# A change to a kernel

A Trainium2 kernel in Tile. Each change is traced through the code before it is run; then its result is given, and at the end why.

## The inputs

From the reference program:

~~~python
D_MODEL = 2048
BATCH = 1
SEQ = 128
DEPTH = 1
DEC_BATCH = 1
DEC_SEQ = 512
PAST_LEN = 128
GRID_W = 64
MIX_W = D_MODEL
GROUP_W = MIX_W // 4
POOL_WINDOWS = (2, 4, 8, 16)
POOL_CH = GROUP_W // len(POOL_WINDOWS)
LRU_W = GROUP_W
LRU_BLOCKS = 8
LRU_BLOCK_W = LRU_W // LRU_BLOCKS
LRU_CONV = 4
LRU_C = 8.0
CM_W = GROUP_W
CM_CONV = 31
NA_HEADS = 8
NA_HEAD_DIM = GROUP_W // NA_HEADS
NA_KH = 8
NA_KW = 16
Q_BLOCK = 128
D_FF = ((8 * D_MODEL // 3 + 255) // 256) * 256
N_MOD = 6
P_POOL = 0
P_LRU_X = P_POOL + GROUP_W
P_LRU_G = P_LRU_X + LRU_W
P_CM = P_LRU_G + LRU_W
P_QKV = P_CM + 2 * CM_W
D_IN = P_QKV + 3 * GROUP_W
EPS = 1e-6
NEG_INF = -1e30
kernel_name = 'hybrid_pool_lru_conv_natten_prefix_step'
~~~

The reference program's inputs, by name, type and shape:

~~~text
x_prompt: float32 [1, 128, 2048]
x_sample: float32 [1, 512, 2048]
cache_k: float32 [1, 1, 128, 8, 64]
cache_v: float32 [1, 1, 128, 8, 64]
state_lru: float32 [1, 1, 2, 512]
c: float32 [1, 2048]
c_ctx: float32 [2048]
w_ada: float32 [1, 2048, 12288]
b_ada: float32 [1, 12288]
g_pre_mix: float32 [1, 2048]
g_post_mix: float32 [1, 2048]
g_pre_ffn: float32 [1, 2048]
g_post_ffn: float32 [1, 2048]
w_in: float32 [1, 2048, 4096]
pool_w: float32 [1, 4, 128, 128]
pool_scale: float32 [1, 512]
lru_conv_w: float32 [1, 4, 512]
lru_conv_b: float32 [1, 512]
lru_gate_w: float32 [1, 2, 2, 8, 64, 64]
lru_gate_b: float32 [1, 2, 2, 512]
lru_lambda: float32 [1, 2, 512]
cm_dw_w: float32 [1, 31, 512]
cm_dw_b: float32 [1, 512]
cm_ln_g: float32 [1, 512]
cm_ln_b: float32 [1, 512]
cm_pw_w: float32 [1, 512, 512]
cm_pw_b: float32 [1, 512]
na_rpb: float32 [1, 8, 15, 31]
w_out: float32 [1, 2048, 2048]
ffn_w1: float32 [1, 2048, 5632]
ffn_w3: float32 [1, 2048, 5632]
ffn_w2: float32 [1, 5632, 2048]
~~~

## The kernel

This version passes the check below. Parts that the changes do not touch are left out, as marked.

~~~python
from contextlib import ExitStack
import concourse.bass as bass
import concourse.tile as tile
from concourse import mybir
from concourse._compat import with_exitstack
F32 = mybir.dt.float32
F32R = mybir.dt.float32r
AF = mybir.ActivationFunctionType
ALU = mybir.AluOpType
AX = mybir.AxisListType
P = 128
D = 2048
TP = 128
TS = 512
T = TP + TS
NT = T // P
KD = D // P
KH = 4
NFF = 44
TH = T // 2
KP = KD // 2
CHUNKS = (8, 8, 8, 8, 8, 4)
NC = len(CHUNKS)
XA = 384
EPS = 1e-6
GW = 64
WINDOWS = (2, 4, 8, 16)
SEQS = ((0, TP), (TP, TS))
V_GPM, V_GPF, V_PS, V_LCW, V_LCB, V_LGB, V_LAM, V_H0 = 0, 16, 32, 36, 52, 56, 72, 80
V_DWW, V_DWB, V_LNG, V_LNB, V_PWB, V_BADA = 88, 212, 216, 220, 224, 228
NV = 228 + 96
def f32(ap):
    return ap.bitcast(F32)
class Stream:
    def __init__(self, nc, pools, part_pools):
        self.nc, self.pools, self.part_pools = nc, pools, part_pools
        self.items, self.pieces = [], []
        self.loaded = self.cut = self.at = 0
        self.ahead = 0
        self.out = {k: 0 for k in pools}
        self.part_out = [0] * len(part_pools)
        self.raw, self.parts = {}, {}
    def add(self, src, dims, split, where="raw"):
        j = len(self.items)
        self.items.append((src, dims, split, where))
        self.pieces += [(j, 0), (j, 1)] if split else [(j, None)]
    @staticmethod
    def size(dims):
        n = 1
        for x in dims:
            n *= x
        return n
    def view(self, t, dims):
        v = t[:, 0:self.size(dims)]
        if len(dims) == 2:
            v = v.rearrange("p (a b) -> p a b", a=dims[0])
        if len(dims) == 3:
            v = v.rearrange("p (a b c) -> p a b c", a=dims[0], b=dims[1])
        return v
    def load(self):
        while self.loaded < len(self.items):
            src, dims, split, where = self.items[self.loaded]
            pool, most = self.pools[where]
            if self.out[where] >= most:
                return
            t = pool().tile([P, 1024], F32, tag="raw", name=f"raw{self.loaded}")
            self.nc.sync.dma_start(out=self.view(t, dims), in_=src)
            self.raw[self.loaded] = t
            self.out[where] += 1
            self.loaded += 1
    def cut_ahead(self, upto):
        while self.cut <= upto and self.cut < len(self.pieces):
            j, half = self.pieces[self.cut]
            if j >= self.loaded:
                return
            src, dims, split, where = self.items[j]
            if split:
                free = [i for i, (pool, most) in enumerate(self.part_pools) if self.part_out[i] < most]
                if not free:
                    return
                i = free[0]
                pool = self.part_pools[i][0]()
                n = self.size(dims) // 2
                t = self.raw[j][:, half * n:half * n + n]
                hi = pool.tile([P, 512], F32R, tag="hi", name=f"hi{self.cut}")
                lo = pool.tile([P, 512], F32R, tag="lo", name=f"lo{self.cut}")
                self.nc.scalar.copy(hi[:, 0:n], t)
                self.nc.vector.tensor_tensor(out=lo[:, 0:n], in0=t, in1=f32(hi[:, 0:n]), op=ALU.subtract)
                self.parts[self.cut] = (hi, lo, i)
                self.part_out[i] += 1
                if half:
                    self.raw.pop(j)
                    self.out[where] -= 1
            self.cut += 1
# ... lines 95 to 107 left out
        j, half = self.pieces[i]
        src, dims, split, where = self.items[j]
# ... lines 110 to 115 left out
def backbone(ctx: ExitStack, tc: tile.TileContext, a, outs):
    nc = tc.nc
    y_all, o_k, o_v, o_st = outs
    pool = lambda name, bufs=1, **kw: ctx.enter_context(tc.tile_pool(name=name, bufs=bufs, **kw))
# ... lines 120 to 122 left out
    rawp = wctx.enter_context(tc.tile_pool(name="rawp", bufs=4))
    partp = wctx.enter_context(tc.tile_pool(name="partp", bufs=4))
    rowp = wctx.enter_context(tc.tile_pool(name="rowp", bufs=2))
    wsctx, ractx = ExitStack(), ExitStack()
    wslots = wsctx.enter_context(tc.tile_pool(name="wslots", bufs=8, side="right"))
    rap = ractx.enter_context(tc.tile_pool(name="rap", bufs=1, side="right"))
    ps = pool("ps", 8, space=bass.MemoryType.PSUM)
    dram = pool("dram", 1, space=bass.MemoryType.DRAM)
    def bank(name):
        return ps.tile([P, 512], F32, tag="b", name=name)
    def mm(out, lhsT, rhs, start, stop):
        nc.tensor.matmul(out=out, lhsT=lhsT, rhs=rhs, start=start, stop=stop)
    vec = const.tile([P, NV], F32, name="vec")
    cst = const.tile([P, P + 96], F32, name="cst")
    ident = cst[:, 0:P]
    ones = const.tile([P, 1], F32, name="ones")
    eps = const.tile([P, 1], F32, name="eps")
    cs = const.tile([P, KD, 32], F32, name="cs")
    S1 = const.tile([P, KD, 2], F32, name="S1")
    H1 = const.tile([P, KD, 2], F32, name="H1")
    S2 = const.tile([P, KD, 2], F32, name="S2")
    H2 = const.tile([P, KD, 2], F32, name="H2")
    gm1 = const.tile([P, 512], F32, name="gm1")
    gm2 = const.tile([P, 512], F32, name="gm2")
    lc = const.tile([P, 2, 8], F32, name="lc")
    sm = const.tile([P, 8, 8], F32, name="sm")
    ssq = const.tile([P, NT, 8], F32, name="ssq")
    mask = cst[:, P:P + 96].rearrange("p (t j) -> p t j", t=3)
    HALF = (slice(0, XA), slice(XA, T))
    RG = [[(rap.tile([P, 4, XA], F32R, name=f"RA{w}{k}") if h == 0 else
            wslots.tile([P, 4, T - XA], F32R, tag="w", name=f"RB{w}{k}")) for k in range(KD // 4)]
# ... lines 154 to 157 left out
    def split_r(k, t):
        for h, s in enumerate(HALF):
            nc.scalar.copy(Rh[k][h], t[:, s])
    def low_r(k, t):
        for h, s in enumerate(HALF):
            nc.vector.tensor_tensor(out=Rl[k][h], in0=t[:, s], in1=f32(Rh[k][h]), op=ALU.subtract)
    pools = {"row": rowp}
    def scope(name, bufs=1, **kw):
        c = ExitStack()
        return c.enter_context(tc.tile_pool(name=name, bufs=bufs, **kw)), c
    def small(name):
        return smallp.tile([P, 1], F32, tag="r", name=name, bufs=12)
    def rsqrt_steps(r, v, t):
        nc.scalar.activation(out=r, in_=v, func=AF.Sqrt)
        nc.vector.reciprocal(out=r, in_=r)
        yield
        nc.vector.tensor_tensor(out=t, in0=v, in1=r, op=ALU.mult)
        nc.vector.tensor_tensor(out=t, in0=t, in1=r, op=ALU.mult)
        yield
        nc.vector.tensor_scalar(out=t, in0=t, scalar1=-0.5, scalar2=1.5, op0=ALU.mult, op1=ALU.add)
        nc.vector.tensor_tensor(out=r, in0=r, in1=t, op=ALU.mult)
    def rsqrt(r, v, t):
        for _ in rsqrt_steps(r, v, t):
            pass
    def token_sum(b, src, first, last):
        for t in range(NT):
            mm(b[:, t:t + 1], src[:, t * P:(t + 1) * P], ones, first, last)
    def spread(v, name):
        bs = [bank(name + "a"), bank(name + "b")]
        for t in range(NT):
            b, c = (bs[0], t) if t < 3 else (bs[1], t - 3)
            mm(b[:, c * P:(c + 1) * P], v[:, t:t + 1].to_broadcast([P, P]), ident, True, True)
        return bs
    ud = dram.tile([32, P, T], F32, name="ud")
    x2d = dram.tile([NT, P, D], F32, name="x2d")
    gd = dram.tile([2, 2, D], F32, name="gd")
    ed = dram.tile([2, P, 2, TH], F32, name="ed")
    ggd = dram.tile([NFF // 2, P, 2, T], F32, name="ggd")
    more = {"n": 0}
    class Count:
        def __init__(self, key):
            self.key = key
        def __gt__(self, n):
            return more[self.key] > n
    st = Stream(nc, {"raw": (lambda: rawp, 4), "ada": (lambda: pools["ada"], 5)},
                [(lambda: partp, 4), (lambda: pools["part"], Count("n"))])
    w_in, w_out, w1, w3, w2 = a["w_in"], a["w_out"], a["w1"], a["w3"], a["w2"]
    def ada_item(m0, sub, k):
        return (a["w_mod"][m0 // 3, sub, k], (2, 512), False, "ada" if m0 == 0 else "raw")
    def gate_item(m, half, k):
        return (a["w_gate"][m // 3, half, k], (4, 256), False)
    order = []
    for i in range(4):
# ... lines 211 to 219 left out
    N_KEPT = 8
    first_order = [order[n][2] for n in range(31, -1, -1)]
    def step(items, emit):
        for it in items:
            st.add(*it)
        return emit
    def add(pairs):
        return [step(items, emit) for items, emit in pairs]
    def merge(main, side, upto=None):
        upto = upto or len(main)
        out, j = [], 0
        for i, m in enumerate(main):
            out.append(m)
            e = min(len(side), (len(side) * (i + 1) + upto - 1) // upto)
            out += side[j:e]
            j = e
        return out + side[j:]
    fillers = []
    def advance(n=1):
        for _ in range(n):
            for f in list(fillers):
                try:
                    next(f)
                except StopIteration:
                    fillers.remove(f)
    def drain():
        while fillers:
            advance()
    acc_bank = {}
    def ada_steps(m0, sub, dS, dH, vg, then=None):
        def one(k):
            def emit():
                g = st.take()
                if k == 0:
                    acc_bank[m0, sub] = bank(f"ada{m0}_{sub}")
                b = acc_bank[m0, sub]
                for j in range(4):
                    mm(b[32 * j:32 * j + 32, 0:256], cs[:, k, :],
                       g[:, j // 2, 256 * (j % 2):256 * (j % 2) + 256], k == 0, k == KD - 1)
                if k == KD - 1:
                    fillers.append(ada_end(m0, sub, dS, dH, vg, then))
            return [ada_item(m0, sub, k)], emit
        return [one(k) for k in range(KD)]
    def ada_end(m0, sub, dS, dH, vg, then):
        b = acc_bank.pop((m0, sub))
        t = pools["row"].tile([P, 512], F32, tag="row", name=f"am{m0}_{sub}")
# ... lines 266 to 287 left out
    def gate_steps(m, dst, row):
        def one(k, half):
            cc = slice(half * 256, half * 256 + 256)
            def emit():
                if k == 0:
                    acc_bank[m] = bank(f"gate{m}_{half}")
                if k == KD - 4:
                    rws = [pools["row"].tile([P, 512], F32, tag="row", name=f"row{m}_{half}_{i}", bufs=2) for i in range(2)]
                    for i in range(2):
                        nc.gpsimd.dma_start(out=rws[i][:, cc], in_=a["rows"][row, i, :, cc])
                    acc_bank[m, "rows"] = rws
                b = acc_bank[m]
                g = st.take()
                for q in range(4):
                    mm(b[32 * q:32 * q + 32, 0:256], cs[:, k, :], g[:, q, :], k == 0, k == KD - 1)
                if k == KD - 1:
                    b = acc_bank.pop(m)
                    rws = acc_bank.pop((m, "rows"))
                    nc.vector.tensor_tensor(out=dst[:, cc], in0=b[:, 0:256], in1=rws[0][:, cc], op=ALU.add)
                    nc.vector.tensor_tensor(out=dst[:, cc], in0=dst[:, cc], in1=rws[1][:, cc], op=ALU.mult)
                    if half:
                        for cond in range(2):
                            nc.gpsimd.dma_start(out=gd[row, cond].rearrange("(q x) -> q x", q=4),
                                                in_=dst[cond:P:32, :])
            return [gate_item(m, half, k)], emit
        return [one(k, half) for half in range(2) for k in range(KD)]
# ... lines 314 to 316 left out
    def gemm_b(b0, b1, hi, lo, ks, first, last):
        for kk, k in enumerate(ks):
            s0, s1 = first and kk == 0, last and kk == len(ks) - 1
            for w, r, x, y in ((hi, Rh, s0, False), (hi, Rl, False, False), (lo, Rh, False, s1)):
                if b0 is not None:
                    mm(b0[:, 0:XA], w[:, kk, :], r[k][0], x, y)
                if b1 is not None:
                    mm(b1[:, 0:T - XA], w[:, kk, :], r[k][1], x, y)
    def sb(name):
        return pools["s"].tile([P, T], F32, tag="s", name=name)
    def part_load(n):
        if n >= N_KEPT and n < 32:
            f = order[n][2]
            t = sb(f"u{f}")
            nc.sync.dma_start(out=t, in_=ud[f])
            parts[f] = t
# ... lines 333 to 348 left out
        def both():
            emit(0)
            emit(1)
# ... lines 352 to 388 left out
    def put_y(k, b0, b1, func, bias, scale):
        tmp = sb(f"y{k}")
        for h, (b, s) in enumerate(((b0, HALF[0]), (b1, HALF[1]))):
            n = s.stop - s.start
            kw = {} if bias is None else {"bias": bias}
            nc.scalar.activation(out=Rh[k][h], in_=b[:, 0:n], func=func, scale=scale, **kw)
            nc.scalar.activation(out=tmp[:, s], in_=b[:, 0:n], func=func, scale=scale, **kw)
        low_r(k, tmp)
    def put_f32(k, t):
        split_r(k, t)
        low_r(k, t)
    Y_CM, Y_POOL, Y_ATT, Y_LRU = 0, 4, 8, 12
    row_of = {Y_POOL: 0, Y_LRU: 4, Y_CM: 8, Y_ATT: 12}
    y_att, y_lru = {}, {}
    def attention():
        raws, combs, vtoks, kvps = {}, {}, {}, {}
        def load_raw(hp):
            r_ = sb(f"rpb{hp}")[:, 0:512].rearrange("p (e x) -> p e x", e=2)
            nc.gpsimd.dma_start(out=r_, in_=a["rpb"][:, 2 * hp:2 * hp + 2, :])
            raws[hp] = r_
        def pre(hp):
            r_ = raws.pop(hp)
            comb = pools["x"].tile([P, 3, 512], F32, tag="comb", name=f"comb{hp}")
# ... lines 412 to 430 left out
            vtok = pools["x"].tile([P, 8, P], F32, tag="vtok", name=f"vtok{hp}", bufs=2)
            kvp = pools["x"].tile([P, 2, P], F32, tag="kvp", name=f"kvp{hp}", bufs=2)
# ... lines 433 to 448 left out
        def cols(t):
            return (0, 24) if t == 0 else (16 * t - 8, 24 if t == 3 else 32)
        def score(hp, t):
# ... lines 452 to 464 left out
            prs = [pools["x"].tile([P, 384], F32, tag="pr", name=f"pr{hp}_{t}_{e}", bufs=2) for e in range(2)]
            s4s = [pools["x"].tile([P, 4], F32, tag="s4", name=f"s4{hp}_{t}_{e}", bufs=6) for e in range(2)]
# ... lines 467 to 498 left out
        def turn(hp, t, prs):
            res = []
            for e in range(2):
                pr = prs[e]
                pb = bank(f"pt{hp}_{t}_{e}")
                pt = pools["x"].tile([P, 384], F32, tag="ptt", name=f"ptt{hp}_{t}_{e}", bufs=2)
# ... lines 505 to 567 left out
    def conv():
        for i in range(4):
# ... lines 570 to 576 left out
            side = pools["x"].tile([P, T], F32, tag="side", name=f"side{i}", bufs=2)
# ... lines 578 to 581 left out
            for n, d in enumerate([d for d in range(-15, 16) if d]):
                for s0, m in SEQS:
# ... lines 584 to 588 left out
                    else:
                        t = pools["x"].tile([P, TS], F32, tag="tap", name=f"tap{i}_{n}_{s0}", bufs=4)
# ... lines 591 to 601 left out
    def conformer_end():
        pw = pools["x"].tile([P, 4, 512], F32, tag="pw", name="pw")
# ... lines 604 to 640 left out
        for _ in range(2):
# ... lines 642 to 673 left out
        def mix_(g):
            o = outs_.pop(g)
            bs = [bank(f"pl{g}a"), bank(f"pl{g}b")]
            for h, s in enumerate(HALF):
                mm(bs[h][:, 0:s.stop - s.start], pwt[:, g, :], o[:, s], True, True)
            put_y(Y_POOL + g, bs[0], bs[1], AF.Copy, None, vec[:, V_PS + g:V_PS + g + 1])
# ... lines 680 to 689 left out
    def lru():
        x_ = pools["x"]
        xb, hf, gws, ri, ms_ = {}, {}, {}, {}, {}
        def load_gw(d):
            for g in range(2):
                gw = sb(f"gw{d}{g}")[:, 0:512].rearrange("p (i c) -> p i c", i=4)
                nc.gpsimd.dma_start(out=gw, in_=a["gate_w"][:, 8 * d + 4 * g:8 * d + 4 * g + 4, :])
                gws[d, g] = gw
        def gates(d, i):
            for g in range(2):
                idx = (d * 2 + g) * 4 + i
                bs = [bank(f"lg{idx}a"), bank(f"lg{idx}b")]
                for h, s in enumerate(HALF):
                    mm(bs[h][:, 0:s.stop - s.start], gws[d, g][:, i, :], xb[i][:, s], True, True)
                o = x_.tile([P, T], F32, tag="l", name=f"lr{idx}", bufs=8)
                for h, s in enumerate(HALF):
                    nc.scalar.activation(out=o[:, s], in_=bs[h][:, 0:s.stop - s.start], func=AF.Sigmoid,
                                         bias=vec[:, V_LGB + idx:V_LGB + idx + 1])
                ri[i, g] = o
        def decays(d, i):
            c = d * 4 + i
            m_ = sb(f"lm{c}")
            nc.scalar.activation(out=m_, in_=ri[i, 0], func=AF.Tanh, scale=lc[:, 1, c:c + 1])
            nc.scalar.activation(out=ri[i, 0], in_=ri[i, 0], func=AF.Exp, scale=lc[:, 0, c:c + 1])
            nc.gpsimd.tensor_tensor(out=ri[i, 1], in0=ri[i, 1], in1=xb[i], op=ALU.mult)
            if d == 1:
                xb.pop(i)
            ms_[i] = m_
# ... lines 718 to 785 left out
    def mixers():
        pools["x"], c = scope("mixp")
        yield from conv()
        yield from conformer_end()
        c.close()
        pools["x"], c = scope("lrup")
        yield from lru()
        c.close()
        pools["x"], c = scope("attp")
        yield from attention()
        c.close()
# ... lines 797 to 814 left out
    def h_low(k):
        low_r(k, xt[k])
        xt[k] = None
    def h_make(k):
        t = xt[k]
        for cond, s in ((0, slice(0, TP)), (1, slice(TP, T))):
            nc.vector.tensor_scalar(out=t[:, s], in0=t[:, s], scalar1=S1[:, k, cond:cond + 1],
                                    scalar2=H1[:, k, cond:cond + 1], op0=ALU.mult, op1=ALU.add)
        split_r(k, t)
        if k % 4:
            h_low(k - 1)
        if k % 4 == 3:
            h_low(k)
    def norms():
        for k in range(4, KD):
            nc.vector.tensor_tensor(out=xt[k], in0=xt[k], in1=rs1, op=ALU.mult)
            if k % 2:
                yield
# ... lines 833 to 846 left out
    def wout_step(n, gi, ts):
        y0, kg = kgroups[gi]
        def emit():
# ... lines 850 to 852 left out
            if gi == 5 and 0 in ts:
                gbank["G"] = pools["y"].tile([P, 512], F32, tag="g0", name=f"g0_{n}")
                gate_rows(0, 0, gbank["G"], slice(n * 512, n * 512 + 512))
            for kk in range(2):
# ... lines 857 to 859 left out
                for t in ts:
# ... lines 861 to 863 left out
                    if s1:
                        b = wbank.pop(t)
                        cc = slice(n * 512, n * 512 + 512)
                        if t not in mix:
                            mix[t] = pools["y" if t < 2 else "x"].tile([P, D], F32, tag="mix", name=f"mix{t}",
                                                                       bufs=2 if t < 2 else 3)
                        jk = pools["x"].tile([P, 512], F32, tag="tm", name=f"jk{n}_{t}", bufs=3)
                        nc.scalar.activation(out=jk, in_=b, func=AF.Square, accum_out=ssq[:, t, n:n + 1])
                        g = gbank.pop("G") if t == 0 else gbank[1][:, cc]
                        nc.vector.tensor_tensor(out=mix[t][:, cc], in0=b, in1=g, op=ALU.mult)
                advance()
        return [(w_out[kg, n], (2, 512), True)], emit
    p_wo = [add([wout_step(0, gi, range(NT)) for gi in range(8)])]
    p_wo.append(add(merge([wout_step(1, gi, range(NT)) for gi in range(8)], later[:16])))
    p_wo.append(add(merge([wout_step(n, gi, (0, 1, 2)) for n in (2, 3) for gi in range(8)], later[16:])))
    p_wo.append(add([wout_step(n, gi, (3, 4)) for n in (2, 3) for gi in range(8)]))
    NP = 7
    ch, cl = [None] * NP, [None] * NP
    A = {}
    units = [(p, wh) for p in range(NFF // 2) for wh in range(2)]
    raw, half, held, cs_, bk = {}, {}, {}, {}, {}
    room = [[lambda: wslots, 0], [lambda: pools["w"], 0]]
    def slot(name, dt=F32):
        for i, r in enumerate(room):
            if r[1] > 0:
                r[1] -= 1
                return r[0]().tile([P, KP, P], dt, tag="w", name=name), i
        raise AssertionError("no slot for " + name)
    def give(got):
        room[got[1]][1] += 1
    def left():
        return sum(r[1] for r in room)
    EARLY = 4
    steps = [(u_, i) for i in range(2) for u_ in range(EARLY)]
    steps += [(u_, i) for u_ in range(len(units)) for i in range(2 if u_ < EARLY else 0, NP)]
    B11, B21, B12, B22 = (0, 0), (1, 0), (0, 1), (1, 1)
    loads = [(u_, kf, True) for kf in (B11, B21) for u_ in range(EARLY)]
    loads += [(u_, kf, False) for u_ in range(len(units)) for kf in (B11, B21, B12, B22)]
    at = {"load": 0}
    def load_weights(spare, until=None):
        while at["load"] < len(loads) and left() > spare and until not in raw:
            u_, kf, early = loads[at["load"]]
            p, wh = units[u_]
            got = slot(f"B{kf[0] + 1}{kf[1] + 1}_{wh}_{p}_{int(early)}")
            nc.sync.dma_start(out=got[0], in_=(w1 if wh == 0 else w3)[p, kf[0], kf[1]])
            raw[u_, kf, early] = got
            at["load"] += 1
    def block(u_, kf, early=False):
        if (u_, kf, early) not in raw:
            load_weights(0, (u_, kf, early))
        return raw[u_, kf, early]
    def minus(out, x, y):
        nc.vector.tensor_tensor(out=out[0], in0=x[0], in1=y[0], op=ALU.subtract)
    def weight_sum(s):
        u_, i = steps[s]
        early = u_ < EARLY and i < 2
        keep = False
        if i == 0:
            t, keep = block(u_, B11, early), not early
        elif i == 1:
            t, keep = block(u_, B21, early), not early
        elif i == 2:
            b22 = block(u_, B22)
# ... lines 927 to 945 left out
        half[s] = (t, keep, hi)
    def weight_low(s):
        t, keep, hi = half.pop(s)
        u_, i = steps[s]
        lo = slot(f"lo{i}_{u_}", F32R)
        nc.vector.tensor_tensor(out=lo[0], in0=t[0], in1=f32(hi[0]), op=ALU.subtract)
        if not keep:
            give(t)
        held[s] = (hi, lo)
    def product(s):
        u_, i = steps[s]
        hi, lo = held.pop(s)
        b = bk[s] = bank(f"m{i}_{u_}")
        o = b[:, 0:TH]
        for j in range(KP):
            mm(o, hi[0][:, j, :], ch[i][:, j, :], j == 0, False)
            mm(o, hi[0][:, j, :], cl[i][:, j, :], False, False)
        for j in range(KP):
            mm(o, lo[0][:, j, :], ch[i][:, j, :], False, j == KP - 1)
        give(lo)
        give(hi)
    def gather(s):
        u_, i = steps[s]
        p, wh = units[u_]
        c = cs_[wh]
        if 2 <= u_ < EARLY and i < 2:
            c11, c12 = c[:, 0, TH:T], c[:, 1, TH:T]
        else:
            c11, c12 = c[:, 0, 0:TH], c[:, 1, 0:TH]
        c21, c22 = c[:, 0, TH:T], c[:, 1, TH:T]
        second = c[:, :, TH:T]
        b = bk.pop(s)[:, 0:TH]
        both = b.rearrange("p (o t) -> p o t", o=1).to_broadcast([P, 2, TH])
        def plus(o, x):
            nc.vector.tensor_tensor(out=o, in0=x, in1=o, op=ALU.add)
        if i == 0:
            nc.scalar.copy(c11, b)
            nc.scalar.copy(c12, b)
        elif i == 1:
            plus(c11, b)
            if 2 <= u_ < EARLY:
                nc.gpsimd.dma_start(out=ed[wh], in_=second)
        elif i == 2:
            if 2 <= u_ < EARLY:
                nc.gpsimd.dma_start(out=c[:, :, 0:TH], in_=ed[wh])
            nc.vector.scalar_tensor_tensor(out=c21, in0=b, scalar=-1.0, in1=c12, op0=ALU.mult, op1=ALU.add)
        elif i == 3:
            plus(c12, b)
            nc.scalar.copy(c22, c12)
        elif i == 4:
            plus(second, both)
        elif i == 5:
            plus(c[:, 1, :].rearrange("p (o t) -> p o t", o=2), both)
            plus(c21, b)
        else:
            plus(c12, b)
            if wh == 0:
                nc.scalar.activation(out=c, in_=c, func=AF.Silu)
            else:
                nc.vector.tensor_tensor(out=c, in0=c, in1=cs_[0], op=ALU.mult)
                nc.gpsimd.dma_start(out=ggd[p], in_=c)
    def token_slot(name, dt=F32R, where=None):
        return pools[where or "c"].tile([P, KP, TH], dt, tag="c", name=name)
    QS = [slice(2 * q, 2 * q + 2) for q in range(4)]
    def token_parts(i, src, before=None):
        for q in range(5):
            if q < 4:
                if before is not None:
                    before(q)
                nc.scalar.copy(ch[i][:, QS[q], :], src(q))
            if q:
                nc.vector.tensor_tensor(out=cl[i][:, QS[q - 1], :], in0=src(q - 1), in1=f32(ch[i])[:, QS[q - 1], :],
                                        op=ALU.subtract)
            if q % 2:
                yield
    def token_op(out, x, y, op):
        return lambda q: nc.vector.tensor_tensor(out=out[:, QS[q], :], in0=x[:, QS[q], :], in1=y[:, QS[q], :], op=op)
    def token_sums(i):
        a11, a12, a21, a22 = (A.get(k) for k in ((0, 0), (0, 1), (1, 0), (1, 1)))
        if i == 6:
            s4 = [slot(f"s4_{q}") for q in range(4)]
            v = [g[0].rearrange("p a b -> p (a b)")[:, 0:2 * TH].rearrange("p (a b) -> p a b", a=2) for g in s4]
            for q in range(4):
                nc.vector.tensor_tensor(out=v[q], in0=a12[:, QS[q], :], in1=a22[:, QS[q], :], op=ALU.subtract)
            ch[i], cl[i] = token_slot("ch6", where="c1"), token_slot("cl6", where="c2")
            for _ in token_parts(i, lambda q: v[q]):
                pass
            for g in s4:
                give(g)
            return
        src, before = {2: (a22, None), 3: (a22, token_op(a22, a21, a22, ALU.add)),
                       4: (a21, token_op(a21, a11, a21, ALU.subtract)),
                       5: (a22, token_op(a22, a22, a11, ALU.subtract))}[i]
        w = ("c2", "c1") if i == 5 else ("c3", "c3")
        if i == 5:
            for q in range(4):
                before(q)
            before = None
        ch[i], cl[i] = token_slot(f"ch{i}", where=w[0]), token_slot(f"cl{i}", where=w[1])
        for _ in token_parts(i, lambda q: src[:, QS[q], :], before):
            pass
    gh, gl, acc, late, gated = {}, {}, {}, [], {}
    F0 = [sum(CHUNKS[:c]) for c in range(NC)]
    def g_load(p):
        if p < NFF // 2:
            r = pools["x"].tile([P, 2, T], F32, tag="graw", name=f"graw{p}", bufs=2)
            nc.gpsimd.dma_start(out=r, in_=ggd[p])
            gh["raw", p] = r
    def g_split(p):
        r = gh.pop(("raw", p))
        for e in range(2):
            f = 2 * p + e
            gh[f] = pools["g"].tile([P, T], F32R, tag="gh", name=f"gh{f}")
            gl[f] = pools["g"].tile([P, T], F32R, tag="gl", name=f"gl{f}")
            nc.scalar.copy(gh[f], r[:, e, :])
            nc.vector.tensor_tensor(out=gl[f], in0=r[:, e, :], in1=f32(gh[f]), op=ALU.subtract)
    def ff2_step(c, n, kg):
        cc = slice(n * 512, n * 512 + 512)
        cf = CHUNKS[c]
        last = c == NC - 1
        by_tile = last and n >= 2
        def evac(t, n):
            b = wbank.pop(t)
            cc = slice(n * 512, n * 512 + 512)
            if c == 0:
                if t not in acc:
                    acc[t] = pools["x"].tile([P, D], F32, tag="acc", name=f"acc{t}", bufs=5)
                nc.scalar.copy(acc[t][:, cc], b)
            else:
                nc.vector.tensor_tensor(out=acc[t][:, cc], in0=b, in1=acc[t][:, cc], op=ALU.add)
            if last:
                jk = pools["x"].tile([P, 512], F32, tag="jk", name=f"jf{n}_{t}")
                nc.scalar.activation(out=jk, in_=acc[t][:, cc], func=AF.Square, accum_out=ssq[:, t, n:n + 1])
                g = G2[:, 0 if t == 0 else 1, cc]
                if n < 2:
                    (nc.gpsimd if n else nc.vector).tensor_tensor(out=acc[t][:, cc], in0=acc[t][:, cc], in1=g, op=ALU.mult)
                else:
                    gated[t, n] = tailp.tile([P, 512], F32, tag="gt", name=f"gt{n}_{t}", bufs=4)
                    (nc.gpsimd if n == 2 else nc.vector).tensor_tensor(out=gated[t, n], in0=acc[t][:, cc], in1=g, op=ALU.mult)
                if n == 3:
                    final(t)
        def part(t, kk, hi, lo):
            tt = slice(t * P, (t + 1) * P)
            f = F0[c] + kk
            mm(wbank[t], gh[f][:, tt], hi[:, 0, :], kk == 0, False)
            mm(wbank[t], gh[f][:, tt], lo[:, 0, :], False, False)
            mm(wbank[t], gl[f][:, tt], hi[:, 0, :], False, kk == cf - 1)
        def emit():
            for h in range(2):
                kk = 2 * kg + h
                if by_tile:
                    late.append(st2.take(hold=len(late)))
                    continue
                hi, lo = st2.take()
                for t in range(NT):
                    if kk == 0:
                        wbank[t] = bank(f"f2_{c}_{n}_{t}")
                    part(t, kk, hi, lo)
                    if kk == cf - 1:
                        evac(t, n)
                advance(1)
            if len(late) == 8:
                for t in range(NT):
                    for i in range(8):
                        if i % 4 == 0:
                            wbank[t] = bank(f"f2l_{i}_{t}")
                        part(t, i % 4, *late[i])
                        if i % 4 == 3:
                            evac(t, 2 + i // 4)
        return [(w2[F0[c] // 2 + kg, n], (2, 512), True)], emit
    def final(t):
        e, v, rs, w = small(f"ef{t}"), small(f"vf{t}"), small(f"rf{t}"), small(f"wf{t}")
        nc.vector.tensor_reduce(out=e, in_=ssq[:, t, 0:3], axis=AX.X, op=ALU.add)
        nc.vector.tensor_scalar(out=e, in0=e, scalar1=1.0 / D, scalar2=EPS, op0=ALU.mult, op1=ALU.add)
        nc.vector.tensor_scalar(out=v, in0=ssq[:, t, 3:4], scalar1=1.0 / D, scalar2=e,
                                op0=ALU.mult, op1=ALU.add)
        rsqrt(rs, v, w)
        for n in (2, 3, 0, 1):
            cc = slice(n * 512, n * 512 + 512)
            o = acc[t][:, cc]
            if n == 0 or (n == 1 and t < NT - 1):
                nc.scalar.activation(out=o, in_=o, func=AF.Copy, scale=rs)
                nc.gpsimd.tensor_tensor(out=o, in0=o, in1=x2s[t][:, cc], op=ALU.add)
            else:
                nc.vector.scalar_tensor_tensor(out=o, in0=gated.pop((t, n)) if n >= 2 else o, scalar=rs,
                                               in1=x2s[t][:, cc], op0=ALU.mult, op1=ALU.add)
            if n % 2:
                cw = slice((n - 1) * 512, (n + 1) * 512)
                nc.sync.dma_start(out=y_all[t * P:(t + 1) * P, cw], in_=acc[t][:, cw])
    def rms_scale(t, n, name, at=0):
        v, r, w = small("v" + name), small("r" + name), small("w" + name)
        nc.vector.tensor_reduce(out=v, in_=ssq[:, t, at:at + n], axis=AX.X, op=ALU.add)
        nc.vector.tensor_scalar(out=v, in0=v, scalar1=1.0 / D, scalar2=EPS, op0=ALU.mult, op1=ALU.add)
        rsqrt(r, v, w)
        return r
    def gate_rows(row, cond, to, cols=slice(0, D)):
        nc.gpsimd.dma_start(out=to, in_=gd[row, cond:cond + 1, cols].to_broadcast([P, cols.stop - cols.start]))
    def run(lst):
        for e in lst:
            e()
    def decay():
        lam = vec[:, V_LAM:V_LAM + 8]
        z, s_, q_, p_, m_ = (sm[:, i, :] for i in range(5))
# ... lines 1149 to 1194 left out
    st.ahead = 12
# ... lines 1196 to 1220 left out
    G = pools["y"].tile([P, D], F32, tag="G", name="G")
# ... lines 1222 to 1226 left out
    def x_load(t, n):
        if t < NT:
            x = pools["x"].tile([P, 512], F32, tag="xt", name=f"xm{t}_{n}", bufs=4)
            nc.gpsimd.dma_start(out=x, in_=a["x"][t * P:(t + 1) * P, n * 512:(n + 1) * 512])
            x_next[t, n] = x
    def chain_a(t):
        xp = pools["x"]
        rs = rms_scale(t, 4, f"m{t}")
        for n in range(4):
            cc = slice(n * 512, n * 512 + 512)
            nc.vector.scalar_tensor_tensor(out=mix[t][:, cc], in0=mix[t][:, cc], scalar=rs, in1=x_next.pop((t, n)),
                                           op0=ALU.mult, op1=ALU.add)
            x_load(t + 1, n)
            if n == 1:
                yield
        nc.gpsimd.dma_start(out=x2d[t], in_=mix[t])
        for n in range(4):
            cc = slice(n * 512, n * 512 + 512)
            jk = xp.tile([P, 512], F32, tag="tm", name=f"jm{n}_{t}", bufs=3)
            nc.scalar.activation(out=jk, in_=mix[t][:, cc], func=AF.Square, accum_out=ssq[:, t, 4 + n:5 + n])
        yield
        r2 = rms_scale(t, 4, f"n{t}", 4)
        dg = xp.tile([P, P], F32, tag="dg", name=f"dg{t}", bufs=4)
        nc.vector.tensor_scalar(out=dg, in0=ident, scalar1=r2, scalar2=None, op0=ALU.mult)
        dgs[t] = dg
        yield
    def chain_b(t, h=None):
        cond = 0 if t == 0 else 1
        dg = dgs[t]
        halves = [x for x in range(2) if t * P < (x + 1) * TH and (t + 1) * P > x * TH]
        h = halves[0] if h is None else h
        lo_, hi_ = max(t * P, h * TH), min((t + 1) * P, (h + 1) * TH)
        n = hi_ - lo_
        for kq in range(4):
            b = bank(f"tp{t}_{h}_{kq}")
            for j in range(4):
                k = 4 * kq + j
                mm(b[:, j * P:j * P + n], mix[t][:, k * P:(k + 1) * P], dg[:, lo_ - t * P:hi_ - t * P], True, True)
            for j in range(4):
                k = 4 * kq + j
                o = A[h, k % 2][:, k // 2, lo_ - h * TH:hi_ - h * TH]
                if j % 2:
                    nc.vector.tensor_scalar(out=o, in0=b[:, j * P:j * P + n], scalar1=S2[:, k, cond:cond + 1],
                                            scalar2=H2[:, k, cond:cond + 1], op0=ALU.mult, op1=ALU.add)
                else:
                    nc.scalar.activation(out=o, in_=b[:, j * P:j * P + n], func=AF.Identity,
                                         scale=S2[:, k, cond:cond + 1], bias=H2[:, k, cond:cond + 1])
            yield
    def idle(n):
        for _ in range(n):
            yield
    def one_by_one(*gens):
        for g in gens:
            yield from g
# ... lines 1281 to 1286 left out
    A[0, 0], A[0, 1] = (token_slot(f"a1{k + 1}", F32, "c1") for k in range(2))
    ch[0], cl[0] = token_slot("ch0", where="c1"), token_slot("cl0", where="c1")
    fillers.append(one_by_one(chain_a(0), chain_a(1), chain_b(0), chain_a(2), chain_b(1), idle(1), chain_b(2, 0),
                              token_parts(0, lambda q: A[0, 0][:, QS[q], :])))
    for idx, e in enumerate(p_wo[3]):
        e()
        if idx in (9, 11, 13, 15):
            room[0][1] += 2
        if idx == 9:
            load_weights(0)
        if idx == 12:
            weight_sum(0)
            weight_low(0)
        if idx == 14:
            weight_sum(1)
            weight_low(1)
            load_weights(0)
    drain()
    part_ctx.close()
    y_ctx.close()
    pools["c2"], c2_ctx = scope("c2", 5, side="right")
    A[1, 0], A[1, 1] = (token_slot(f"a2{k + 1}", F32, "c2") for k in range(2))
    ch[1], cl[1] = token_slot("ch1", where="c2"), token_slot("cl1", where="c2")
    ct_ = pools["c2"].tile([P, 2, 2, T], F32, tag="c", name="cs")
    cs_[0], cs_[1] = ct_[:, 0], ct_[:, 1]
    fillers.append(one_by_one(chain_a(3), chain_a(4), token_parts(1, lambda q: A[0, 1][:, QS[q], :]),
                              chain_b(2, 1), chain_b(3), chain_b(4)))
    n = len(steps)
    def up(s_):
        if s_ + 2 < n:
            u_, i = steps[s_ + 2]
            if ch[i] is None:
                token_sums(i)
            weight_sum(s_ + 2)
        if s_:
            gather(s_ - 1)
        if s_ + 2 < n:
            weight_low(s_ + 2)
        product(s_)
    for s_ in range(n):
        if s_ == 6:
            drain()
            x_ctx.close()
            wctx.close()
            pools["c3"], c3_ctx = scope("c3", 6)
            pools["w"], w_ctx = scope("wp", 3)
            room[1][1] = 3
            load_weights(4)
        up(s_)
        load_weights(2 if s_ < 6 else 4 if s_ < NP * EARLY else 3)
        if s_ < 6:
            advance(4)
    gather(n - 1)
    w_ctx.close()
    c3_ctx.close()
    c2_ctx.close()
    c1_ctx.close()
    wsctx.close()
    raw2, raw2_ctx = scope("raw2", 4)
    part2, part2_ctx = scope("part2", 4)
    pools["x"], f_ctx = scope("fp")
    pools["g"], g_ctx = scope("gp", 16, side="right")
    st2 = Stream(nc, {"raw": (lambda: raw2, 4)}, [(lambda: part2, 4), (lambda: pools["part"], Count("n"))])
    st = st2
    pools["row"] = pools["x"]
    g2 = gate_steps(5, gm2, 1)
    ff = []
    for c in range(NC):
        lst = [ff2_step(c, n, kg) for n in range(4) for kg in range(CHUNKS[c] // 2)]
        ff.append(add(merge(lst, g2[16 * (c - 1):16 * c]) if c in (1, 2) else lst))
    st2.ahead = 4
    st2.load()
    more["n"] = 0
    g_load(0)
    g_load(1)
    for p in range(CHUNKS[0] // 2):
        g_split(p)
        g_load(p + 2)
    for c in range(NC - 1):
        todo = list(range(F0[c + 1] // 2, (F0[c + 1] + CHUNKS[c + 1]) // 2)) if c + 1 < NC - 1 else []
        for i, e in enumerate(ff[c]):
            e()
            if todo and i % 3 == 2:
                p = todo.pop(0)
                g_split(p)
                g_load(p + 2)
        for f in range(F0[c], F0[c] + CHUNKS[c]):
            gh.pop(f), gl.pop(f)
    g_ctx.close()
    pools["g"], g_ctx = scope("gq", 4)
    for p in range(F0[NC - 1] // 2, NFF // 2):
        g_split(p)
        g_load(p + 2)
    tailp, t_ctx = scope("tailp", side="right")
    G2 = tailp.tile([P, 2, D], F32, name="G2")
    for cond in range(2):
        gate_rows(1, cond, G2[:, cond, :])
    x2s = []
    for t in range(NT):
        x = tailp.tile([P, D], F32, name=f"x2_{t}")
        nc.gpsimd.dma_start(out=x, in_=x2d[t])
        x2s.append(x)
    pools["part"], part_ctx = scope("partx2", 4, side="right")
    more["n"] = 4
    run(ff[NC - 1])
    more["n"] = 0
    part_ctx.close()
    t_ctx.close()
    g_ctx.close()
    f_ctx.close()
    part2_ctx.close()
    raw2_ctx.close()
    ms.__exit__(None, None, None)
_IN_ORDER = (
    [3, 2, 1, 0] + [x + i for i in range(3, -1, -1) for x in (28, 24, 20)]
    + [x + i for i in range(3, -1, -1) for x in (8, 4)] + [x + i for i in range(3, -1, -1) for x in (16, 12)]
)
_CONST = {}
def _constants():
    import numpy as np
    if not _CONST:
        m = np.full((8, 16, 3, 32), -1e30, np.float32)
        for ty, t in enumerate((0, 1, 3)):
            for cl in range(16):
                s = min(max(16 * t + cl - 8, 0), 48) - (16 * t - 8)
                m[:, cl, ty, s:s + 16] = 0.0
        _CONST["cst"] = np.concatenate([np.eye(128, dtype=np.float32), m.reshape(128, 96)], axis=1)
# ... lines 1414 to 1421 left out
def _layout(x):
    import numpy as np
    A = {k: np.asarray(v) for k, v in x.items()}
# ... lines 1425 to 1469 left out
def kernel(**inputs):
# ... lines 1471 to 1475 left out
    for name, v in _layout(inputs).items():
        v = _np.ascontiguousarray(v)
        arrays[f"in_{name}_dram"] = v
        args[name] = nc.dram_tensor(f"in_{name}_dram", v.shape, mybir.dt.from_np(v.dtype), kind="ExternalInput").ap()
    outs = []
    for i, shape in enumerate(((T, D), (TP, 512), (TP, 512), (2, 512))):
        outs.append(nc.dram_tensor(f"out_{i}_dram", shape, F32, kind="ExternalOutput").ap())
# ... lines 1483 to 1489 left out
~~~

## The check

Each version is built for the chip and then run in the instruction-level simulator with its race detector on. The run must end, and the outputs must be finite and agree with the reference within bounds. A version can fail by a data race, a semaphore race, a deadlock, NaN or inf, wrong values, a read of memory that it has not written, or a refusal by the build. The simulator fills memory that was never written with NaN and refuses most reads of bytes that still belong to an earlier tile. Tile gives a tile its slot at its first write; tiles of one tag take their slots in the order in which the code first writes them, while other ready work may be reordered; a deadlock over slots is found when the kernel is built.

## Change 1, to the kernel above

~~~diff
--- before.py
+++ after.py
@@ -60,10 +60,10 @@
     def load(self):
         while self.loaded < len(self.items):
             src, dims, split, where = self.items[self.loaded]
-            pool, most = self.pools[where]
+            pool, most, *tag = self.pools[where]
             if self.out[where] >= most:
                 return
-            t = pool().tile([P, 1024], F32, tag="raw", name=f"raw{self.loaded}")
+            t = pool().tile([P, 1024], F32, tag=(tag or ["raw"])[0], name=f"raw{self.loaded}")
             self.nc.sync.dma_start(out=self.view(t, dims), in_=src)
             self.raw[self.loaded] = t
             self.out[where] += 1
@@ -191,7 +191,7 @@
     ud = dram.tile([32, P, T], F32, name="ud")
     x2d = dram.tile([NT, P, D], F32, name="x2d")
     gd = dram.tile([2, 2, D], F32, name="gd")
-    ed = dram.tile([2, P, 2, TH], F32, name="ed")
+    ed = dram.tile([12, P, 2, TH], F32, name="ed")
     ggd = dram.tile([NFF // 2, P, 2, T], F32, name="ggd")
     more = {"n": 0}
     class Count:
@@ -881,7 +881,7 @@
     ch, cl = [None] * NP, [None] * NP
     A = {}
     units = [(p, wh) for p in range(NFF // 2) for wh in range(2)]
-    raw, half, held, cs_, bk = {}, {}, {}, {}, {}
+    raw, half, held, cs_, bk, far_ = {}, {}, {}, {}, {}, {}
     room = [[lambda: wslots, 0], [lambda: pools["w"], 0]]
     def slot(name, dt=F32):
         for i, r in enumerate(room):
@@ -893,11 +893,11 @@
         room[got[1]][1] += 1
     def left():
         return sum(r[1] for r in room)
-    EARLY = 4
-    steps = [(u_, i) for i in range(2) for u_ in range(EARLY)]
+    EARLY = 10
+    steps = [(0, 0), (1, 0), (0, 1), (1, 1)] + [(u_, i) for u_ in range(2, EARLY) for i in range(2)]
     steps += [(u_, i) for u_ in range(len(units)) for i in range(2 if u_ < EARLY else 0, NP)]
     B11, B21, B12, B22 = (0, 0), (1, 0), (0, 1), (1, 1)
-    loads = [(u_, kf, True) for kf in (B11, B21) for u_ in range(EARLY)]
+    loads = [(u_, (B11, B21)[i], True) for u_, i in steps[:2 * EARLY]]
     loads += [(u_, kf, False) for u_ in range(len(units)) for kf in (B11, B21, B12, B22)]
     at = {"load": 0}
     def load_weights(spare, until=None):
@@ -968,10 +968,13 @@
         u_, i = steps[s]
         p, wh = units[u_]
         c = cs_[wh]
-        if 2 <= u_ < EARLY and i < 2:
-            c11, c12 = c[:, 0, TH:T], c[:, 1, TH:T]
-        else:
-            c11, c12 = c[:, 0, 0:TH], c[:, 1, 0:TH]
+        c11, c12 = c[:, 0, 0:TH], c[:, 1, 0:TH]
+        far = 2 <= u_ < EARLY
+        if far and i < 2:
+            if i == 0:
+                far_[u_] = slot(f"far{u_}")
+            fv = far_[u_][0].rearrange("p a b -> p (a b)")[:, 0:2 * TH].rearrange("p (a b) -> p a b", a=2)
+            c11, c12 = fv[:, 0, :], fv[:, 1, :]
         c21, c22 = c[:, 0, TH:T], c[:, 1, TH:T]
         second = c[:, :, TH:T]
         b = bk.pop(s)[:, 0:TH]
@@ -983,11 +986,12 @@
             nc.scalar.copy(c12, b)
         elif i == 1:
             plus(c11, b)
-            if 2 <= u_ < EARLY:
-                nc.gpsimd.dma_start(out=ed[wh], in_=second)
+            if far:
+                nc.gpsimd.dma_start(out=ed[u_], in_=fv)
+                give(far_.pop(u_))
         elif i == 2:
-            if 2 <= u_ < EARLY:
-                nc.gpsimd.dma_start(out=c[:, :, 0:TH], in_=ed[wh])
+            if far:
+                nc.gpsimd.dma_start(out=c[:, :, 0:TH], in_=ed[u_])
             nc.vector.scalar_tensor_tensor(out=c21, in0=b, scalar=-1.0, in1=c12, op0=ALU.mult, op1=ALU.add)
         elif i == 3:
             plus(c12, b)
@@ -1046,17 +1050,22 @@
             pass
     gh, gl, acc, late, gated = {}, {}, {}, [], {}
     F0 = [sum(CHUNKS[:c]) for c in range(NC)]
-    def g_load(p):
+    def g_load(p, where=None):
         if p < NFF // 2:
-            r = pools["x"].tile([P, 2, T], F32, tag="graw", name=f"graw{p}", bufs=2)
-            nc.gpsimd.dma_start(out=r, in_=ggd[p])
+            if where:
+                r = pools[where].tile([P, 2, T], F32, tag="c", name=f"graw{p}")
+            else:
+                r = pools["x"].tile([P, 2, T], F32, tag="graw", name=f"graw{p}", bufs=2)
+            nc.sync.dma_start(out=r, in_=ggd[p])
             gh["raw", p] = r
     def g_split(p):
         r = gh.pop(("raw", p))
+        chunk = max(c for c in range(NC) if F0[c] <= 2 * p)
+        gp = pools["g" if chunk == NC - 1 else f"g{chunk % 2}"]
         for e in range(2):
             f = 2 * p + e
-            gh[f] = pools["g"].tile([P, T], F32R, tag="gh", name=f"gh{f}")
-            gl[f] = pools["g"].tile([P, T], F32R, tag="gl", name=f"gl{f}")
+            gh[f] = gp.tile([P, T], F32R, tag="gh", name=f"gh{f}")
+            gl[f] = gp.tile([P, T], F32R, tag="gl", name=f"gl{f}")
             nc.scalar.copy(gh[f], r[:, e, :])
             nc.vector.tensor_tensor(out=gl[f], in0=r[:, e, :], in1=f32(gh[f]), op=ALU.subtract)
     def ff2_step(c, n, kg):
@@ -1080,7 +1089,7 @@
                 if n < 2:
                     (nc.gpsimd if n else nc.vector).tensor_tensor(out=acc[t][:, cc], in0=acc[t][:, cc], in1=g, op=ALU.mult)
                 else:
-                    gated[t, n] = tailp.tile([P, 512], F32, tag="gt", name=f"gt{n}_{t}", bufs=4)
+                    gated[t, n] = wslots.tile([P, 512], F32, tag="w", name=f"gt{n}_{t}")
                     (nc.gpsimd if n == 2 else nc.vector).tensor_tensor(out=gated[t, n], in0=acc[t][:, cc], in1=g, op=ALU.mult)
                 if n == 3:
                     final(t)
@@ -1309,8 +1318,9 @@
     ch[1], cl[1] = token_slot("ch1", where="c2"), token_slot("cl1", where="c2")
     ct_ = pools["c2"].tile([P, 2, 2, T], F32, tag="c", name="cs")
     cs_[0], cs_[1] = ct_[:, 0], ct_[:, 1]
-    fillers.append(one_by_one(chain_a(3), chain_a(4), token_parts(1, lambda q: A[0, 1][:, QS[q], :]),
-                              chain_b(2, 1), chain_b(3), chain_b(4)))
+    for _ in token_parts(1, lambda q: A[0, 1][:, QS[q], :]):
+        pass
+    fillers.append(one_by_one(chain_a(3), chain_a(4), chain_b(2, 1), chain_b(3), chain_b(4)))
     n = len(steps)
     def up(s_):
         if s_ + 2 < n:
@@ -1323,8 +1333,10 @@
         if s_ + 2 < n:
             weight_low(s_ + 2)
         product(s_)
-    for s_ in range(n):
-        if s_ == 6:
+    sums_at = {8: 2, 11: 3, 13: 4, 15: 5, 17: 6}
+    st2 = Stream(nc, {"raw": (lambda: wslots, 4, "w")}, [(lambda: pools["part2"], 4), (lambda: pools["part"], Count("n"))])
+    for s_ in range(n - 1):
+        if s_ == 7:
             drain()
             x_ctx.close()
             wctx.close()
@@ -1332,39 +1344,50 @@
             pools["w"], w_ctx = scope("wp", 3)
             room[1][1] = 3
             load_weights(4)
+        if s_ in sums_at:
+            token_sums(sums_at[s_])
         up(s_)
-        load_weights(2 if s_ < 6 else 4 if s_ < NP * EARLY else 3)
-        if s_ < 6:
-            advance(4)
-    gather(n - 1)
+        load_weights(3 if s_ < 7 else 4 if s_ < 2 * EARLY + 5 else 3)
+        if s_ < 7:
+            advance(3)
+        if s_ == n - 6:
+            g_load(0, "c1")
+            g_load(1, "c1")
+    pools["row"] = None
+    g2 = gate_steps(5, gm2, 1)
+    ff = []
+    st = st2
+    for c in range(NC):
+        lst = [ff2_step(c, n_, kg) for n_ in range(4) for kg in range(CHUNKS[c] // 2)]
+        ff.append(add(merge(lst, g2[16 * (c - 1):16 * c]) if c in (1, 2) else lst))
+    st2.ahead = 4
+    room[0][1] -= 4
+    assert room[0][1] >= 0
+    st2.load()
+    gather(n - 2)
+    product(n - 1)
     w_ctx.close()
     c3_ctx.close()
+    pools["part2"], part2_ctx = scope("part2", 4)
+    more["n"] = 0
+    pools["g0"], ga_ctx = scope("ga", 8)
+    st2.cut_ahead(3)
+    g_split(0)
+    g_split(1)
+    gather(n - 1)
     c2_ctx.close()
     c1_ctx.close()
-    wsctx.close()
-    raw2, raw2_ctx = scope("raw2", 4)
-    part2, part2_ctx = scope("part2", 4)
-    pools["x"], f_ctx = scope("fp")
-    pools["g"], g_ctx = scope("gp", 16, side="right")
-    st2 = Stream(nc, {"raw": (lambda: raw2, 4)}, [(lambda: part2, 4), (lambda: pools["part"], Count("n"))])
-    st = st2
+    pools["x"], f_ctx = scope("fp", side="right")
     pools["row"] = pools["x"]
-    g2 = gate_steps(5, gm2, 1)
-    ff = []
-    for c in range(NC):
-        lst = [ff2_step(c, n, kg) for n in range(4) for kg in range(CHUNKS[c] // 2)]
-        ff.append(add(merge(lst, g2[16 * (c - 1):16 * c]) if c in (1, 2) else lst))
-    st2.ahead = 4
-    st2.load()
-    more["n"] = 0
-    g_load(0)
-    g_load(1)
-    for p in range(CHUNKS[0] // 2):
-        g_split(p)
-        g_load(p + 2)
+    pools["g1"], gb_ctx = scope("gb", 8, side="right")
+    g_load(2)
+    g_load(3)
     for c in range(NC - 1):
         todo = list(range(F0[c + 1] // 2, (F0[c + 1] + CHUNKS[c + 1]) // 2)) if c + 1 < NC - 1 else []
         for i, e in enumerate(ff[c]):
+            if c == 0 and i < 2:
+                g_split(i + 2)
+                g_load(i + 4)
             e()
             if todo and i % 3 == 2:
                 p = todo.pop(0)
@@ -1372,7 +1395,8 @@
                 g_load(p + 2)
         for f in range(F0[c], F0[c] + CHUNKS[c]):
             gh.pop(f), gl.pop(f)
-    g_ctx.close()
+    gb_ctx.close()
+    ga_ctx.close()
     pools["g"], g_ctx = scope("gq", 4)
     for p in range(F0[NC - 1] // 2, NFF // 2):
         g_split(p)
@@ -1392,10 +1416,10 @@
     more["n"] = 0
     part_ctx.close()
     t_ctx.close()
+    f_ctx.close()
     g_ctx.close()
-    f_ctx.close()
     part2_ctx.close()
-    raw2_ctx.close()
+    wsctx.close()
     ms.__exit__(None, None, None)
 _IN_ORDER = (
     [3, 2, 1, 0] + [x + i for i in range(3, -1, -1) for x in (28, 24, 20)]
~~~

### Trace

1. The hunks in order.
- `Stream.load`: optional third element gives the tag; default "raw".
- `ed`: 2 entries become 12.
- `far_` dict added.
- `EARLY` 4 to 10; new order of `steps`; `loads` follows the steps.
- `gather`: far units use a `slot()` tile, [P, 2, 320] inside 1024 floats, stored to `ed[u_]`, read back at i == 2.
- `g_load`: optional pool, queue now sync. `g_split`: pools `g0`, `g1`, `g` by chunk.
- `gated` moves from `tailp` to `wslots`, tag "w".
- `token_parts(1, ...)` runs at once instead of as a filler.
- `sums_at`, `st2` over `wslots`; loop to n-2; scopes change at 7; spare 3/4/3; two `g_load` into `c1`.
- The tail: stream built early, `room[0][1] -= 4`, last product and gather outside the loop, new pools `ga` and `gb`, with `fp` and `gb` on the right.
- First chunk splits pairs 2 and 3 inside the loop. Close order changed.

2. Does the new tag syntax break a user? `pool, most, *tag = self.pools[where]` gives `[]` for two-element entries, so "raw". For `st2` it gives ["w"]. `cut_ahead` reads only `part_pools`. `take` is partly left out; the visible bookkeeping is `out[where]`, unchanged.

3. Step order. Steps 0..3 are (0,0),(1,0),(0,1),(1,1); 4..19 are (2,0),(2,1)...(9,0),(9,1); step 20 is (0,2). `loads` 0..19 match these keys with early True, which is what `block(u_, B11, early)` and B21 ask. Units 0 and 1 keep c11 and c12 in `cs_`; far units no longer touch `cs_` before i == 2, so those values survive until steps 20 and on.

4. Far storage. At i == 0 both halves of `fv` are written by `nc.scalar.copy`; at i == 1 `plus(c11, b)` adds into half 0, then `dma_start(out=ed[u_], in_=fv)` and `give`. u_ runs 2..9, below 12. At i == 2 the readback fills `c[:, :, 0:TH]` before `scalar_tensor_tensor` reads c12. `ed` is a DRAM tile, so the write and the read are ordered by tracked dependencies. Unit 2's readback comes after unit 0's and 1's last gathers, in emission order. Every byte of `ed[u_]` read was written.

5. Can `slot()` run out? Start: idx 9 gives 2, both loaded; idx 11 and 13 add 2 each; weights 0 and 1 leave 2, both loaded; idx 15 adds 2. Entering s=0, 2 are free.
- s=0: hi 1, lo 0, give 1, product gives 3. No load.
- s=1: 2, 1, 2, 4, load to 3. s=2..4 are the same.
- s=5: hi 2, gather(4) far 1, lo 0, give 1, product 3; no load.
- s=6: block for step 8 is not in `raw`, `load_weights(0, key)` makes 2; hi 1; gather(5) gives far, 2; lo 1; give 2; product 4; load to 3.
- s=7: +3 makes 6, load to 4; hi 3, far 2, lo 1, give 2, product 4.
- s=8: hi 3, far back 4, lo 3, give 4, product 6, load to 4.
- s=9..17 alternate like 7 (up part) and 8, always starting at 4. At s=17 `token_sums(6)` takes four of exactly 4 and returns them before `up`.

6. s=18, step (0,2). Held: 4 for hi/lo, one far, two blocks; 4 free. B22 needs two more loads: 2 free. The i == 2 body is partly left out. Counting no slot for it, hi leaves 1, gather(17) returns far before lo, so lo leaves 1. Even one more temporary would fit. From s=25 the spare is 3: at each early unit's i == 2 there are 4 hi/lo plus 4 blocks, 3 free, as for the non-early units that already run with 3. No shortage follows from the printed lines.

7. Token sums. Order is still 2,3,4,5,6 at s = 8,11,13,15,17, all before `up(18)` asks for ch[2], and after the `drain()` at 7, past which `chain_b` is finished. `c3` holds ch/cl 2,3,4: six tiles for six bufs. ch5 takes a21's `c2` slot (last read at i=4), cl5 takes a11's, ch6 a12's, cl6 a22's. `token_parts(1)` reads `A[0, 1]`, which is complete once the `drain()` just before is passed.

8. `g_load(0, "c1")` at s = n-6. Step n-7 is (43,0), the last reader of ch0 and cl0, already emitted. The two graw tiles (5120 bytes in 10240-byte slots) take those. cl5 and ch6 stay. `ggd[0]` and `ggd[1]` were written by units 1 and 3. `g_split(0)`, `g_split(1)` read them before `c1_ctx.close()`.

9. Tail slots. After s = n-2 only hi/lo of step n-1 are held, assuming blocks are returned as in `give`: 9 free of 11, at least 6 in room 0, so the assert holds. `st2.load()` writes four tiles into "w" slots whose former users are all emitted; product(n-1) needs none of them. No cycle. `n` is still `len(steps)`; the comprehension uses `n_`.

10. Stack order. Left: w, c3 closed, then part2, ga; ga closed, gq; gq, part2 closed. Right: wslots, c1, c2; c2, c1 closed, then fp, gb; gb closed, tailp, partx2; partx2, tailp, fp, wslots closed. Last in, first out on each side. `gather(n-1)` precedes the closing of `c2` with `cs_`.

11. Space in the last phase, bytes per partition: fp = 10240 graw + 40960 acc + 2048 jk + 4096 row = 57344; gq 20480; part2 16384; partx2 16384; wslots 32768; tailp 16384 + 40960 = 57344. Sum 200704. Constants: 1296 + 896 + 8 + 2048 + 512 + 4096 + 64 + 256 + 160 = 9336, padding to 32 bytes adds about 72, small tiles 384: about 9792. Total about 210496 against about 208 KiB, the usable size the Trainium skill's SBUF page gives. It fits by about 2.4 KiB, unless an unseen constant is larger than that. The ff loop itself: 9792 + 16384 + 40960 + 32768 + 57344 + 40960 = 198208. The handover with c1 (4) and c2 (5): 9792 + 57344 + 92160 + 32768 = 192064. The c3/wp phase is unchanged at about 208448.

12. g pools. Chunk 0 is in g0, chunk 1 in g1, chunk 2 in g0 while c=1 runs, after chunk 0's last reads; chunk 4 in g0 during c=3; chunk 5 in gq. g0 and g1 each hold 8 gh and 8 gl. At c=0, i=0 and 1 split pairs 2 and 3; step i reads pair i, so pair 2 is ready by i=2 and pair 3 by i=3. `g_load(4)` and `(5)` precede `g_split(4)`. graw never exceeds 2 live.

13. `gated`: all raws have been cut once `late` holds 8, and `final(t)` frees two tiles per t, within 8 slots of 4096 bytes. GpSimd writes SBUF here; its inputs are SBUF. `pools["row"] = None` is replaced before any gate step runs. The early `cut_ahead(3)` cuts items 0 and 1 into exactly 4 part2 pairs.

14. Weighing. No fault was found. The riskiest new accesses are the far tiles, closed by `give(far_.pop(u_))` after the store and by the count of step 5, and the last-phase space, closed with about 2.4 KiB left. What remains open is only in unseen lines. The forecast is a pass.

Verdict before the run: it passes the check (chance of passing: 85 in 100).

### Result

The version passed the check. It also gave the right result on a Trainium2 chip.

## Why change 1 passed

A near version read memory that it had not written, or went out of bounds:

~~~text
RuntimeError: Attempt to read data for sbuf tensor ch1_9520 (id: 1395) accessed memory that's potentially conflicting with
  - ptt3_2_1_7226 (line 504, id: 1009)
  - ptt3_3_0_7284 (line 504, id: 1016)
  - ptt3_3_1_7291 (line 504, id: 1017)
  - ptt3_4_1_7358 (line 504, 
~~~

From that version to this one:

~~~diff
--- before.py
+++ after.py
@@ -1319,6 +1319,7 @@
     ct_ = pools["c2"].tile([P, 2, 2, T], F32, tag="c", name="cs")
     cs_[0], cs_[1] = ct_[:, 0], ct_[:, 1]
-    fillers.append(one_by_one(chain_a(3), chain_a(4), token_parts(1, lambda q: A[0, 1][:, QS[q], :]),
-                              chain_b(2, 1), chain_b(3), chain_b(4)))
+    for _ in token_parts(1, lambda q: A[0, 1][:, QS[q], :]):
+        pass
+    fillers.append(one_by_one(chain_a(3), chain_a(4), chain_b(2, 1), chain_b(3), chain_b(4)))
     n = len(steps)
     def up(s_):
~~~

The easiest break is the new order `steps = [(0, 0), (1, 0), (0, 1), (1, 1)] + ...`. It moves the first reader of `ch[1]` from `product(4)` to `product(2)`.

In the near version `token_parts(1, ...)` sat in the filler behind `chain_a(3)` and `chain_a(4)`, which yield three times each. `advance(3)` ran after `up(0)` and after `up(1)`, so exactly those six yields were used up. `up(2)` then emitted `mm(o, hi[0][:, j, :], ch[i][:, j, :], ...)` with i = 1 before any line had written `ch1`. The message fits: the read of `ch1_9520` touches bytes still recorded for the old attention tiles `ptt3_...`. That the reader is the matmul of `product(2)` is likely, since the message does not name it.

This version runs `for _ in token_parts(1, ...): pass` right after `ch[1]` and `cl[1]` are made, so all four quarters are written before the step loop. Its source `A[0, 1]` is complete by then, because `chain_b(0)`, `chain_b(1)` and `chain_b(2, 0)` have all ended once the preceding `drain()` is passed.

The passing kernel was protected by its order: (0, 1) was step 4, and `advance(4)` had run four times by then, 16 calls where nine finish the parts.

The rule, no read before the first write, comes from the check and the message.

The trace in hindsight. The forecast was right, but the deciding risk was only half closed. Step 7 shows that the source `A[0, 1]` is complete when `token_parts(1)` runs. No step asks when `ch[1]` is first read: step 3 walks the new step order only for `loads` and `cs_`, and step 14 names the far tiles and the space as riskiest. The slot counts of step 5, the 210496 bytes of step 11 and the pool slots of step 7 recount the same. The pass settles the last-phase space and the slot count around step (0, 2), which rested on the left-out body of `weight_sum`. Step 9 rested on an assumption about returned blocks, and the assert held in the build.

To carry over. When a change reorders steps whose operands are produced by fillers, count the filler calls made before each operand's new first reader and check that they reach its writer.
